# A change to a kernel

A Trainium2 kernel in Tile for eight cores. Each change is traced through the code before it is run; then its result is given, and at the end why.

## The inputs

From the reference program:

~~~python
D_MODEL = 1024
BATCH = 1
SEQ = 512
DEPTH = 2
N_A_LAYERS = DEPTH // 2
N_B_LAYERS = DEPTH - N_A_LAYERS
S5_GROUP = 16
S5_GROUPS = D_MODEL // S5_GROUP
S5_STATE = 64
DT_MIN = 1e-3
DT_MAX = 1e-1
LAMBDA_RE_MAX = -1e-4
HEAD_DIM = 64
N_Q_HEADS = D_MODEL // HEAD_DIM
N_KV_HEADS = 4
Q_PER_KV = N_Q_HEADS // N_KV_HEADS
WINDOW = 128
BLOCK = 128
D_FF = 4 * D_MODEL
NORM_EPS = 1e-5
kernel_name = "yoco_s5_swa_sink_hybrid"
_drawn_inputs = setup_float32
def setup_float32(seed: int = 0) -> dict:
    key = jax.random.key(0)
    ks = jax.random.split(key, 26)
    f32 = jnp.float32
    nrm = lambda k, shape, s: jax.random.normal(k, shape, f32) * s
    G, P, GC, D = S5_GROUPS, S5_STATE, S5_GROUP, D_MODEL
    HQ = N_Q_HEADS * HEAD_DIM
    HKV = N_KV_HEADS * HEAD_DIM
    x = jax.random.normal(ks[0], (BATCH, SEQ, D), f32)
    norm_mix = 1.0 + nrm(ks[1], (DEPTH, D), 0.02)
    norm_mlp = 1.0 + nrm(ks[2], (DEPTH, D), 0.02)
    norm_kv = 1.0 + nrm(ks[3], (D,), 0.02)
    norm_final = 1.0 + nrm(ks[4], (D,), 0.02)
    s5_a_re = -0.5 + nrm(ks[5], (N_A_LAYERS, G, P), 0.01)
    s5_a_im = (jnp.pi * jnp.arange(P, dtype=f32))[None, None, :] + nrm(ks[6], (N_A_LAYERS, G, P), 0.01)
    s5_log_dt = jax.random.uniform(ks[7], (N_A_LAYERS, G), f32, math.log(DT_MIN), math.log(DT_MAX))
    s5_b_re = nrm(ks[8], (N_A_LAYERS, G, P, GC), (2.0 * GC) ** -0.5)
    s5_b_im = nrm(ks[9], (N_A_LAYERS, G, P, GC), (2.0 * GC) ** -0.5)
    s5_c_re = nrm(ks[10], (N_A_LAYERS, G, GC, P), P ** -0.5)
    s5_c_im = nrm(ks[11], (N_A_LAYERS, G, GC, P), P ** -0.5)
    s5_d = nrm(ks[12], (N_A_LAYERS, D), 1.0)
    s5_w_glu = nrm(ks[13], (N_A_LAYERS, D, 2 * D), D ** -0.5)
    s5_b_glu = nrm(ks[14], (N_A_LAYERS, 2 * D), 0.01)
    w_kv = nrm(ks[15], (D, 2 * HKV), D ** -0.5)
    b_kv = nrm(ks[16], (2 * HKV,), 0.01)
    w_q = nrm(ks[17], (N_B_LAYERS, D, HQ), D ** -0.5)
    b_q = nrm(ks[18], (N_B_LAYERS, HQ), 0.01)
    sinks = nrm(ks[19], (N_B_LAYERS, N_Q_HEADS), 0.5)
    w_o = nrm(ks[20], (N_B_LAYERS, HQ, D), HQ ** -0.5)
    b_o = nrm(ks[21], (N_B_LAYERS, D), 0.01)
    w_mlp_in = nrm(ks[22], (DEPTH, D, D_FF), D ** -0.5)
    w_mlp_out = nrm(ks[23], (DEPTH, D_FF, D), D_FF ** -0.5)
    return {"x": x, "norm_mix": norm_mix, "norm_mlp": norm_mlp, "norm_kv": norm_kv,
            "norm_final": norm_final, "s5_a_re": s5_a_re, "s5_a_im": s5_a_im,
            "s5_log_dt": s5_log_dt, "s5_b_re": s5_b_re, "s5_b_im": s5_b_im,
            "s5_c_re": s5_c_re, "s5_c_im": s5_c_im, "s5_d": s5_d, "s5_w_glu": s5_w_glu,
            "s5_b_glu": s5_b_glu, "w_kv": w_kv, "b_kv": b_kv, "w_q": w_q, "b_q": b_q,
            "sinks": sinks, "w_o": w_o, "b_o": b_o, "w_mlp_in": w_mlp_in,
            "w_mlp_out": w_mlp_out}
def setup_float32(seed=0):
    import zlib
    import numpy as np
    out = dict(_drawn_inputs(seed))
    spreads = {}
    factors = {'norm_mix': 6.371,
     'norm_kv': 8.0,
     'norm_final': 8.074,
     's5_a_re': 64.0,
     's5_b_glu': 8.0,
     'b_kv': 46.775,
     'b_q': 8.0,
     'sinks': 64.0,
     'b_o': 46.278}
    for name, (base, spread) in spreads.items():
        noise = np.random.default_rng([zlib.crc32(name.encode()), seed]).standard_normal(out[name].shape)
        drawn = base * np.exp(spread * noise) if base else spread * noise
        out[name] = __import__('jax').numpy.asarray(drawn.astype(out[name].dtype))
    for name, factor in factors.items():
        out[name] = (out[name] * factor).astype(out[name].dtype)
    return out
def setup_inputs():
    return {k: jnp.asarray(v).astype(jnp.bfloat16) for k, v in setup_float32(0).items()}
~~~

## The kernel

This version passes the check below.

~~~python
import numpy as np
import ml_dtypes
import concourse.bass as bass
from concourse import mybir
from concourse.kernels.custom_comms.operand import get_peer_info
from concourse.libnrt import PhysicalAddress, logical_to_physical_core_id
BF = mybir.dt.bfloat16
F32 = mybir.dt.float32
H16 = mybir.dt.float16
ALU = mybir.AluOpType
ACTF = mybir.ActivationFunctionType
AX = mybir.AxisListType
ALL = ("core_a", "core_b", "hbm")
G8 = [list(range(8))]
ENG3 = {mybir.EngineType.PE, mybir.EngineType.DVE, mybir.EngineType.Activation}
MAGIC = 12582912.0
EPS = 1e-5
TWO_PI = 6.2831853
def input_shard_spec():
    return {
        "s5_a_re": (None, ALL, None),
        "s5_a_im": (None, ALL, None),
        "s5_log_dt": (None, ALL),
        "s5_b_re": (None, ALL, None, None),
        "s5_b_im": (None, ALL, None, None),
        "s5_c_re": (None, ALL, None, None),
        "s5_c_im": (None, ALL, None, None),
        "s5_d": (None, ALL),
        "w_mlp_in": (None, None, ALL),
        "w_mlp_out": (None, ALL, None),
    }
def _consts():
    bf = ml_dtypes.bfloat16
    ident = np.eye(128, dtype=np.float32).astype(bf)
    fc = np.zeros((128, 78), np.float32)
    fc[:, 0:9] = np.arange(9)
    fc[:64, 9], fc[64:, 9] = .25, .5
    fc[:64, 10], fc[64:, 10] = .5, .75
    fc[:, 11] = .25
    fc[:64, 12], fc[64:, 12] = 1., -1.
    fc[:, 13] = TWO_PI * fc[:, 12]
    fc[:, 14:78] = np.arange(64)
    i = np.arange(64)[:, None]
    j = np.arange(192)[None, :]
    diff = i + 128 - j
    band = (diff >= 0) & (diff < 128)
    masks = np.zeros((8, 128, 192), np.float32)
    for r in range(8):
        ok = band & (64 * r - 128 + j >= 0)
        m = np.where(ok, 0.0, 1e30)
        masks[r] = np.concatenate([m, m], axis=0)
    return ident, fc, masks.reshape(1024, 192).astype(bf)
def kernel(tc, ins, outs):
    nc = tc.nc
    v_, s_, g_, t_, sy = nc.vector, nc.scalar, nc.gpsimd, nc.tensor, nc.sync
    out = outs[0]
    ident_np, fc_np, mask_np = _consts()
    ident_d = nc.inline_tensor(ident_np, name="c_ident")
    fc_d = nc.inline_tensor(fc_np, name="c_fc")
    mask_d = nc.inline_tensor(mask_np, name="c_mask")
    def bc(ap, axis, n):
        ap = ap.unsqueeze(axis)
        shp = list(ap.shape)
        shp[axis] = n
        return ap.to_broadcast(shp)
    def copyx(eng, o, i):
        if eng is s_:
            s_.copy(o, i)
        else:
            eng.tensor_copy(o, i)
    import contextlib
    with contextlib.ExitStack() as es:
        P = es.enter_context(tc.sbuf_pool(name="main", bufs=1))
        PS = es.enter_context(tc.psum_pool(name="ps", bufs=7))
        PZ = es.enter_context(tc.psum_pool(name="pz", bufs=1))
        def psum(shape, dt=F32, name="ps"):
            return PS.tile(shape, dt, tag="ps", name=name)
        def sb(shape, dt, name, tag=None):
            return P.tile(shape, dt, name=name, tag=tag or name)
        pid_s = sy.partition_id()
        pid_t = t_.partition_id()
        pid_v = v_.partition_id()
        x = ins["x"]
        X1 = sb([128, 4, 1024], BF, "X1", "big")
        ar = sb([16, 128], BF, "ar")
        dr = sb([8, 128], BF, "dr")
        ldt = sb([128, 8], BF, "ldt")
        ident = sb([128, 128], BF, "ident")
        fc = sb([128, 78], F32, "fc")
        Y = sb([128, 2, 8, 16], BF, "Y")
        Cn = sb([128, 2, 2, 64], BF, "Cn")
        sy.dma_start(out=ident[:], in_=ident_d[:, :])
        for i, nm in enumerate(["s5_a_re", "s5_a_im"]):
            sy.dma_start(out=ar[8 * i:8 * i + 8, :].rearrange("g (a p) -> g a p", a=2), in_=bc(ins[nm][0], 1, 2))
        sy.dma_start(out=ldt[:], in_=ins["s5_log_dt"][0].partition_broadcast(128))
        sy.dma_start(out=fc[:], in_=fc_d[:, :])
        xv = x[0].rearrange("(k t u) d -> t k u d", t=2, u=4)
        for i, nm in enumerate(["s5_c_re", "s5_c_im"]):
            sy.dma_start(out=Cn[:, i, :, :], in_=bc(ins[nm][0].rearrange("g c p -> (g c) p"), 1, 2))
        for q in range(2):
            for t2 in range(2):
                sy.dma_start(out=X1[64 * t2:64 * t2 + 64, 2 * q:2 * q + 2, :], in_=xv[t2][:, 2 * q:2 * q + 2, :])
        for i, nm in enumerate(["s5_b_re", "s5_b_im"]):
            for d in range(2):
                g_.dma_start(out=Y[64 * d:64 * d + 64, i, :, :], in_=ins[nm][0].rearrange("g p c -> p g c"))
        sy.dma_start(out=dr[:].rearrange("g (t c) -> g t c", t=8), in_=bc(ins["s5_d"][0].rearrange("(g c) -> g c", c=16), 1, 8))
        gm = sb([128, 128], BF, "gm")
        sy.dma_start(out=gm[:], in_=ins["norm_mix"][0, bass.ds(pid_s * 128, 128)].partition_broadcast(128))
        wglu = sb([128, 8, 2048], BF, "wglu", "W")
        xr = sb([64, 1024], BF, "xr")
        NV = 48
        vec = sb([NV, 128], BF, "vec")
        brow = sb([1, 3600], BF, "brow")
        mask = sb([128, 192], BF, "mask")
        rows = lambda ap: ap.rearrange("(m p) -> m p", p=128)
        small = [
            (xr[:], x[0, bass.ds(pid_s * 64, 64), :]),
            (brow[:, 0:2048], ins["s5_b_glu"][:, :]),
            (vec[8:24, :], ins["norm_mlp"][:, :].rearrange("l (m p) -> (l m) p", p=128)),
            (vec[0:8, :], rows(ins["norm_mix"][1])),
            (vec[24:32, :], rows(ins["norm_kv"][:])),
            (vec[32:40, :], rows(ins["b_o"][0])),
            (vec[40:48, :], rows(ins["norm_final"][:])),
        ]
        late_small = [
            (brow[:, 2048:2560], ins["b_kv"][:].unsqueeze(0)),
            (brow[:, 2560:3584], ins["b_q"][:, :]),
            (brow[:, 3584:3600], ins["sinks"][:, :]),
            (mask[:], mask_d[bass.ds(pid_s * 128, 128), :]),
        ]
        for kc in range(8):
            sy.dma_start(out=wglu[:, kc, :], in_=ins["s5_w_glu"][0, kc * 128:kc * 128 + 128, :])
            if kc < 7:
                sy.dma_start(out=small[kc][0], in_=small[kc][1])
        win, wout = [], []
        win0 = sb([128, 8, 512], BF, "win0")
        def load_in(l, wi, trig=None, qs=(0, 1)):
            for q in qs:
                d = sy.dma_start(out=wi[:, 4 * q:4 * q + 4, :],
                                 in_=ins["w_mlp_in"][l, 512 * q:512 * q + 512, :].rearrange("(a p) f -> p a f", p=128))
                if trig is not None:
                    after(d, trig)
            if qs[0] == 0:
                win.append(wi)
        def load_out(l, wo, trig, qs=(0, 1)):
            for q in qs:
                d = sy.dma_start(out=wo[:, 2 * q:2 * q + 2, :],
                                 in_=ins["w_mlp_out"][l, 256 * q:256 * q + 256, :].rearrange("(a p) f -> p a f", p=128))
                after(d, trig)
            if qs[0] == 0:
                wout.append(wo)
        load_in(0, win0, None, (0,))
        wkv = sb([128, 8, 512], BF, "wkv")
        def load_kv(k0, k1, trig=None):
            d = sy.dma_start(out=wkv[:, k0:k1, :], in_=ins["w_kv"][128 * k0:128 * k1, :].rearrange("(a p) f -> p a f", p=128))
            if trig is not None:
                after(d, trig)
        wq = sb([128, 8, 1024], BF, "wq")
        W2 = sb([128, 16384], BF, "W2", "W")
        wo_ = W2[:, 0:8192].rearrange("p (a f) -> p a f", a=8)
        def after(dma, trig):
            tc.add_manual_dep(dma.ins, trig.ins.name,
                              mybir.DependencyInfo(mybir.DependencyClass.Sync, mybir.DependencyReason.DATA), reason="pace")
        wqr = W2[:, 8192:16384].rearrange("p (a f) -> p a f", a=8)
        def load_q(q, trig):
            after(sy.dma_start(out=wqr[:, 2 * q:2 * q + 2, :],
                               in_=ins["w_q"][0, 256 * q:256 * q + 256, :].rearrange("(a p) f -> p a f", p=128)), trig)
        def load_o(q, trig):
            if True:
                after(sy.dma_start(out=wo_[:, 4 * q:4 * q + 4, :],
                                   in_=ins["w_o"][0, 512 * q:512 * q + 512, :].rearrange("(a p) f -> p a f", p=128)), trig)
        tt = lambda o, a, b, op: v_.tensor_tensor(out=o, in0=a, in1=b, op=op)
        gt = lambda o, a, b, op: g_.tensor_tensor(out=o, in0=a, in1=b, op=op)
        tw = sb([128, 4], F32, "tw")
        preload = lambda i, src, fn: s_.activation(tw[:, i:i + 1], src, fn, scale=0.0)
        ones = sb([128, 128], BF, "ones")
        hones = sb([128, 128], H16, "hones")
        id2 = sb([128, 64], H16, "id2")
        pz = PZ.tile([128, 512], F32, name="pz")
        def warm(n):
            for _ in range(n):
                t_.matmul(pz[:].rearrange("p (a b) -> p a b", a=4), lhsT=ident[:], rhs=bc(ones[:], 1, 4), start=True, stop=True)
        nh = sb([128, 4], F32, "nh")
        qp = sb([128, 1], F32, "qp")
        Az = sb([128, 8, 144], H16, "Az")
        Az2 = sb([128, 8, 128], H16, "Az2")
        Bp = sb([128, 8, 240], H16, "Bp")
        zc = sb([128, 8, 65], H16, "zc")
        zs = sb([128, 8, 65], H16, "zs")
        id16 = sb([128, 128], H16, "id16")
        swp = sb([128, 128], H16, "swp")
        kva = sb([128, 4, 10, 64], H16, "kva")
        s5 = tc.manual_schedule(engines=ENG3 | {mybir.EngineType.Pool})
        s5.__enter__()
        v_.memset(ones[:], 1.0)
        v_.memset(hones[:], 0.0)
        for h in range(2):
            v_.memset(hones[64 * h:64 * h + 64, 64 * h:64 * h + 64], 1.0)
        v_.memset(nh[:], -0.5)
        v_.memset(qp[:], TWO_PI / 4)
        v_.memset(Bp[:, :, 0:112], 0.0)
        v_.memset(Bp[:, :, 128:240], 0.0)
        v_.memset(zc[:, :, 0:1], 0.0)
        r8m = sb([128, 8, 64], F32, "r8m")
        v_.memset(r8m[:, :, 0:1], 0.0)
        v_.memset(zs[:, :, 0:1], 0.0)
        v_.tensor_copy(tw[:, 3:4], ones[:, bass.ds(pid_v, 1)])
        preload(0, ones[:, 0:1], ACTF.Exp)
        hT = sb([128, 8, 64], F32, "hT")
        jv, off, oc = fc[:, 0:9], fc[:, 9:11], fc[:, 11:12]
        sg, sg2, kk = fc[:, 12:13], fc[:, 13:14], fc[:, 14:78]
        dt = sb([128, 8], F32, "dt")
        s_.activation(dt[:], ldt[:], ACTF.Exp)
        pa = psum([128, 16], BF, "pa")
        t_.transpose(pa[:], ar[:], ident[0:16, 0:16])
        t_.matmul(pz[:, 0:16], lhsT=ident[:], rhs=ones[:, bass.ds(pid_t, 16)], start=True, stop=True)
        v_.tensor_copy(id16[:], ident[:])
        for h in range(2):
            v_.tensor_copy(id2[64 * h:64 * h + 64, :], id16[64 * h:64 * h + 64, 64 * h:64 * h + 64])
        v_.tensor_copy(swp[:, 0:64], id16[:, 64:128])
        v_.tensor_copy(swp[:, 64:128], id16[:, 0:64])
        lre = sb([128, 8], F32, "lre")
        aim = sb([128, 8], F32, "aim")
        dsk = sb([128, 8], F32, "dsk")
        red = sb([128, 8], F32, "red")
        f = sb([128, 8], F32, "f")
        f8 = sb([128, 2, 8], F32, "f8")
        mg = sb([128, 160], F32, "mg")
        an = sb([128, 160], F32, "an")
        rn = sb([128, 160], F32, "rn")
        lgj = lambda t: t[:, 0:144].rearrange("p (l g j) -> p l g j", l=2, g=8)
        jb = bc(bc(jv, 1, 2), 2, 8)
        v_.tensor_scalar(out=lre[:], in0=pa[:, 0:8], scalar1=-1e-4, scalar2=None, op0=ALU.min)
        v_.tensor_copy(aim[:], pa[:, 8:16])
        tt(red[:], lre[:], dt[:], ALU.mult)
        v_.scalar_tensor_tensor(out=f[:], in0=aim[:], scalar=0.15915494309189535, in1=dt[:], op0=ALU.mult, op1=ALU.mult)
        v_.tensor_scalar(out=f8[:, 0], in0=f[:], scalar1=8.0, scalar2=None, op0=ALU.mult)
        v_.tensor_scalar(out=f8[:, 1], in0=f8[:, 0], scalar1=MAGIC, scalar2=MAGIC, op0=ALU.add, op1=ALU.subtract)
        tt(f8[:, 0], f8[:, 0], f8[:, 1], ALU.subtract)
        a2 = sb([128, 8, 64], F32, "a2")
        rc = sb([128, 512], F32, "rc")
        rs_ = sb([128, 512], F32, "rs_")
        a2f = a2[:].rearrange("p g k -> p (g k)")
        gt(a2[:], bc(kk, 1, 8), bc(f8[:, 0], 2, 64), ALU.mult)
        tt(lgj(mg), jb, bc(bc(red[:], 1, 2), 3, 9), ALU.mult)
        v_.tensor_copy(mg[:, 144:160].rearrange("p (a g) -> p a g", a=2), bc(red[:], 1, 2))
        s_.activation(mg[:], mg[:], ACTF.Exp)
        preload(1, mg[:, 0:1], ACTF.Sin)
        g_.tensor_copy(r8m[:, :, 1:64], bc(lgj(mg)[:, 0, :, 8], 2, 63))
        ss = sb([128, 4], F32, "ss")
        junk = sb([128, 1024], BF, "junk", "part0")
        def square(u):
            s_.activation(junk[:], X1[:, u, :], ACTF.Square, accum_out=ss[:, u:u + 1])
        tt(lgj(an), jb, bc(bc(f[:], 1, 2), 3, 9), ALU.mult)
        tt(lgj(an), lgj(an), bc(bc(off, 2, 8), 3, 9), ALU.add)
        v_.tensor_scalar(out=an[:, 144:152], in0=f[:], scalar1=0.25, scalar2=None, op0=ALU.add)
        v_.tensor_copy(an[:, 152:160], f[:])
        v_.tensor_scalar(out=rn[:], in0=an[:], scalar1=MAGIC, scalar2=MAGIC, op0=ALU.add, op1=ALU.subtract)
        tt(an[:], an[:], rn[:], ALU.subtract)
        s_.activation(an[:], an[:], ACTF.Sin, scale=TWO_PI)
        ka = sb([128, 6, 8], F32, "ka")
        tt(ka[:, 0], lre[:], lre[:], ALU.mult)
        tt(ka[:, 1], aim[:], aim[:], ALU.mult)
        tt(ka[:, 0], ka[:, 0], ka[:, 1], ALU.add)
        v_.reciprocal(ka[:, 0], ka[:, 0])
        v_.tensor_scalar(out=rs_[:], in0=a2f, scalar1=MAGIC, scalar2=MAGIC, op0=ALU.add, op1=ALU.subtract)
        tt(rs_[:], a2f, rs_[:], ALU.subtract)
        pc = psum([128, 2, 128], BF, "pc")
        for i in range(2):
            t_.transpose(pc[:, i, :], Cn[:, i].rearrange("p a b -> p (a b)"), ident[:])
        pdk = psum([128, 8], BF, "pdk")
        t_.transpose(pdk[:], dr[:], ident[0:8, 0:8])
        CT = sb([128, 2, 8, 16], BF, "CT")
        for u in range(4):
            square(u)
            if u == 0:
                s_.copy(CT[:].rearrange("p a g c -> p a (g c)"), pc[:])
        s_.copy(dsk[:], pdk[:])
        s_.activation(rc[:], rs_[:], ACTF.Abs)
        s_.activation(rs_[:], rs_[:], ACTF.Sin, scale=sg2)
        s_.activation(rc[:], rc[:], ACTF.Sin, scale=-TWO_PI, bias=qp[:])
        L = sb([128, 160], F32, "L")
        tt(L[:], an[:], mg[:], ALU.mult)
        Lv = lgj(L)
        c1, s1 = L[:, 144:152], L[:, 152:160]
        Am = sb([128, 8, 9, 16], H16, "Am")
        At = sb([128, 8, 9, 16], H16, "At")
        stt = v_.scalar_tensor_tensor
        stt(out=ka[:, 1], in0=c1, scalar=-1.0, in1=lre[:], op0=ALU.add, op1=ALU.mult)
        tt(ka[:, 2], s1, aim[:], ALU.mult)
        stt(out=ka[:, 4], in0=c1, scalar=-1.0, in1=aim[:], op0=ALU.add, op1=ALU.mult)
        tt(ka[:, 3], s1, lre[:], ALU.mult)
        tt(ka[:, 1], ka[:, 1], ka[:, 2], ALU.add)
        tt(ka[:, 3], ka[:, 3], ka[:, 4], ALU.subtract)
        stt(out=ka[:, 4], in0=ka[:, 1], scalar=sg, in1=ka[:, 0], op0=ALU.mult, op1=ALU.mult)
        stt(out=ka[:, 5], in0=ka[:, 3], scalar=sg, in1=ka[:, 0], op0=ALU.mult, op1=ALU.mult)
        E = sb([128, 2, 8, 8], F32, "E")
        Et = sb([128, 2, 8, 8], F32, "Et")
        kb = lambda i: bc(bc(ka[:, i], 1, 2), 3, 8)
        Lr = Lv[:, :, :, 7::-1]
        tt(E[:], Lr, kb(4), ALU.mult)
        tt(Et[:], Lr, kb(5), ALU.mult)
        tt(E[:, 0], E[:, 0], Et[:, 1], ALU.add)
        tt(E[:, 1], E[:, 1], Et[:, 0], ALU.subtract)
        VT = sb([128, 8, 8, 16], H16, "VT")
        Vt = sb([128, 8, 8, 16], H16, "Vt", "part3")
        tt(Vt[:], bc(Y[:, 1], 2, 8), bc(E[:, 1], 3, 16), ALU.mult)
        tt(VT[:], bc(Y[:, 0], 2, 8), bc(E[:, 0], 3, 16), ALU.mult)
        tt(VT[:], VT[:], Vt[:], ALU.add)
        rsx = sb([128, 4], F32, "rsx")
        gt(At[:], bc(CT[:, 1], 2, 9), bc(Lv[:, 1], 3, 16), ALU.mult)
        g_.tensor_scalar(out=ss[:], in0=ss[:], scalar1=1.0 / 1024, scalar2=EPS, op0=ALU.mult, op1=ALU.add)
        gt(rsx[:], ss[:], nh[:], ALU.pow)
        gt(Am[:], bc(CT[:, 0], 2, 9), bc(Lv[:, 0], 3, 16), ALU.mult)
        for i in range(10):
            t_.matmul(pz[:].rearrange("p (a b) -> p a b", a=4), lhsT=CT[:, 0].rearrange("p g c -> p (g c)"), rhs=bc(ones[:], 1, 4), start=True, stop=True)
        pv_ = psum([128, 8, 128], H16, "pv")
        for g in range(8):
            t_.transpose(pv_[:, g, :], VT[:, g].rearrange("p t c -> p (t c)"), id16[:])
        V = sb([128, 8, 128], H16, "V")
        for h in range(2):
            s_.copy(V[:, 4 * h:4 * h + 4], pv_[:, 4 * h:4 * h + 4])
        rh = sb([128, 2, 512], H16, "rh")
        s_.copy(rh[:, 0], rc[:])
        s_.copy(rh[:, 1], rs_[:])
        preload(2, rc[:, 0:1], ACTF.Gelu_apprx_tanh)
        warm(4)
        un = sb([128, 8, 4, 16], H16, "un")
        for u in range(4):
            stt(out=un[:, :, u, :], in0=X1[:, u, bass.ds(pid_v * 128, 128)].rearrange("p (g c) -> p g c", c=16),
                scalar=rsx[:, u:u + 1], in1=gm[:].rearrange("p (g c) -> p g c", c=16), op0=ALU.mult, op1=ALU.mult)
        pu = psum([128, 8, 64], H16, "pu")
        for g in range(8):
            for t2 in range(2):
                h = slice(64 * t2, 64 * t2 + 64)
                t_.transpose(pu[h, g, :], un[h, g].rearrange("p u c -> p (u c)"), id16[h, h])
        U = sb([128, 8, 64], H16, "U")
        azv = Az[:].rearrange("p g (j c) -> p g j c", c=16)
        gt(azv[:, 0:4], Am[:, 0:4], At[:, 0:4], ALU.add)
        v_.tensor_copy(U[:], pu[:])
        tt(azv[:, 4:8], Am[:, 4:8], At[:, 4:8], ALU.add)
        Ud = sb([128, 8, 64], H16, "Ud")
        gt(Ud[:], U[:], bc(dsk[:], 2, 64), ALU.mult)
        p1 = psum([128, 8, 64], F32, "p1")
        p2 = psum([128, 8, 64], F32, "p2")
        for g in range(8):
            t_.matmul(p1[:, g, :], lhsT=V[:, g, :], rhs=U[:, g, :], start=True, stop=True)
        for g in range(8):
            t_.matmul(p2[0:64, g, :], lhsT=V[:, g, 64:128], rhs=U[:, g, :], start=True, stop=True)
            t_.matmul(p2[64:128, g, :], lhsT=V[:, g, 0:64], rhs=U[:, g, :], start=True, stop=True)
        v_.tensor_copy(Bp[:, :, 112:128], VT[:, :, 7, :])
        w1 = sb([128, 512], H16, "w1")
        w2 = sb([128, 512], H16, "w2")
        tt(w1[:], p1[:].rearrange("p g k -> p (g k)"), rc[:], ALU.mult)
        tt(w2[:], p2[:].rearrange("p g k -> p (g k)"), rs_[:], ALU.mult)
        tt(w1[:], w1[:], w2[:], ALU.add)
        z = sb([128, 512], H16, "z")
        v_.tensor_tensor_scan(out=z[:], data0=r8m[:].rearrange("p g k -> p (g k)"), data1=w1[:], initial=0.0,
                              op0=ALU.mult, op1=ALU.add)
        tt(zc[:, :, 1:65], z[:].rearrange("p (g k) -> p g k", g=8), rh[:, 0].rearrange("p (g k) -> p g k", g=8), ALU.mult)
        tt(zs[:, :, 1:65], z[:].rearrange("p (g k) -> p g k", g=8), rh[:, 1].rearrange("p (g k) -> p g k", g=8), ALU.mult)
        MT = sb([128, 8, 128], H16, "MT")
        for q in (1, 0):
            ps2 = psum([128, 4, 128], F32, "ps2")
            t_.matmul(ps2[:], lhsT=swp[:], rhs=Az[:, 4 * q:4 * q + 4, 16:144], start=True, stop=True)
            s_.copy(Az2[:, 4 * q:4 * q + 4, :], ps2[:])
            pm = psum([128, 4, 128], F32, "pm")
            for g4 in range(4):
                g = 4 * q + g4
                for tp in range(8):
                    t_.matmul(pm[:, g4, 16 * tp:128], lhsT=Bp[:, g, 112 - 16 * tp:240 - 16 * tp],
                              rhs=Az[:, g, 0:128 - 16 * tp], start=(tp == 0), stop=(tp == 7), skip_group_check=True)
            s_.copy(MT[:, 4 * q:4 * q + 4, :], pm[:])
        py = psum([128, 4, 128], F32, "py")
        terms = [(lambda g: Ud[:, g, :], lambda g: id16[:]), (lambda g: zc[:, g, 0:64], lambda g: Az[:, g, 16:144]),
                 (lambda g: zs[:, g, 0:64], lambda g: Az2[:, g]), (lambda g: U[:, g, :], lambda g: MT[:, g, :])]
        for i, (lt, rt_) in enumerate(terms):
            for g4 in range(4):
                for gh in range(2):
                    g = gh * 4 + g4
                    t_.matmul(py[64 * gh:64 * gh + 64, g4, :], lhsT=lt(g), rhs=rt_(g), start=(i == 0 and g4 == 0), stop=(i == 3),
                              skip_group_check=True)
        yg = sb([128, 8, 4, 16], H16, "yg")
        s_.activation(yg[:].rearrange("p t g c -> p g t c"), py[:].rearrange("p g (t c) -> p g t c", c=16), ACTF.Gelu_apprx_tanh)
        ysb = sb([128, 8, 64], H16, "ysb")
        yv = ysb[:].rearrange("p s (k t) -> p t (s k)", t=8)
        for b in range(2):
            pt = psum([128, 4, 64], H16, f"pt{b}")
            for t in range(4 * b, 4 * b + 4):
                for gh in range(2):
                    h = slice(64 * gh, 64 * gh + 64)
                    t_.transpose(pt[h, t - 4 * b, :], yg[h, t].rearrange("p g c -> p (g c)"), id16[h, h])
            copyx(s_ if b == 0 else v_, yv[:, 4 * b:4 * b + 4, :], pt[:])
        px = psum([128, 8, 64], BF, "px")
        for m in range(8):
            t_.transpose(px[:, m, :], xr[:, 128 * m:128 * m + 128], ident[0:64, 0:64])
        s_.copy(hT[:], px[:])
        pvec = psum([128, NV], BF, "pvec")
        t_.transpose(pvec[:], vec[0:NV, :], ident[0:NV, 0:NV])
        vc = sb([128, NV], F32, "vc")
        s_.copy(vc[:], pvec[:])
        gmix1, gmlp, gkv, bo, gfin = vc[:, 0:8], [vc[:, 8:16], vc[:, 16:24]], vc[:, 24:32], vc[:, 32:40], vc[:, 40:48]
        s5.__exit__(None, None, None)
        ya = sb([128, 8, 64], H16, "ya")
        with tc.collective(replica_groups=G8, shared_outs=[ya[:]], sems=1) as cc:
            n = cc.remote_dma_broadcast_einops(ya[:], ysb[:], remote_sem=cc.sems[0], rearrange="R p S f -> S p R f")
            trig = cc.last_trigger
            cc.wait_inc(cc.sems[0], n, acquire=[ya[:]])
        for _ in range(5):
            t_.matmul(pz[:], lhsT=id16[:], rhs=ysb[:].rearrange("p a b -> p (a b)"), start=True, stop=True)
        load_in(0, win0, trig, (1,))
        load_kv(2, 4, trig)
        sqs = sb([128, 8, 64], BF, "sqs")
        class Stats:
            def __init__(self):
                self.ps = psum([128, 64], F32, "pms")
            def piece(self, m0, m1):
                self.square(m0, m1)
                self.sum(m0, m1)
            def square(self, m0, m1):
                s_.activation(sqs[:, m0:m1], hT[:, m0:m1], ACTF.Square)
            def sum(self, m0, m1):
                for m in range(m0, m1):
                    t_.matmul(self.ps[:], lhsT=ones[:], rhs=sqs[:, m, :], start=(m == 0), stop=(m == 7))
            def done(self):
                ms = P.tile([128, 64], F32, name="ms", tag="ms", bufs=2)
                v_.tensor_scalar(out=ms[:], in0=self.ps[:], scalar1=1.0 / 1024, scalar2=EPS, op0=ALU.mult, op1=ALU.add)
                return ms
        def mlp(l, produce, post, loads=None, late=None, more=lambda i: None, perm=lambda kc: None, mid=lambda trig: None):
            hg = P.tile([128, 4, 2, 64], H16, name=f"hg{l}", tag="hg")
            ag = [P.tile([128, 8, 2, 64], H16, name=f"ag{l}{q}", tag=f"ag{q}") for q in range(4)]
            with tc.collective(replica_groups=G8, shared_outs=[a[:] for a in ag], sems=4) as cc:
                for q in range(4):
                    produce(q)
                    tt(hg[:, q], hT[:, 2 * q:2 * q + 2, :], bc(gmlp[l][:, 2 * q:2 * q + 2], 2, 64), ALU.mult)
                    n = cc.remote_dma_broadcast_einops(ag[q][:], hg[:, q], remote_sem=cc.sems[q], repeat="R p k f -> S p R k f")
                    cc.wait_inc(cc.sems[q], n, acquire=[ag[q][:]])
                    if q == 2:
                        trig = cc.last_trigger
            if loads:
                loads(trig, cc.last_trigger)
            st = Stats()
            for q in range(4):
                st.square(2 * q, 2 * q + 2)
            if l == 0:
                preload(3, sqs[:, 7, 0:1], ACTF.Sqrt)
            act = [P.tile([128, 512], BF, name=f"act{l}{m}", tag=f"act{m}") for m in range(4)]
            pu_ = [psum([128, 512], F32, f"up{l}{m}") for m in range(4)]
            for q in range(4):
                order = [(k, m) for k in range(2) for m in range(4)] if q < 3 else [(k, m) for m in range(4) for k in range(2)]
                for k, m in order:
                    t_.matmul(pu_[m][:].rearrange("p (r t) -> p r t", r=8), lhsT=win[l][:, 2 * q + k, 128 * m:128 * m + 128],
                              rhs=ag[q][:, :, k, :], start=(q == 0 and k == 0), stop=(q == 3 and k == 1))
            man = tc.manual_schedule(engines=ENG3)
            man.__enter__()
            rms = sb([128, 64], F32, f"rms{l}")
            for m in range(4):
                rl = P.tile([128, 512], H16, name="rl", tag="rl", bufs=2)
                s_.activation(rl[:], pu_[m][:], ACTF.Relu)
                tt(act[m][:], rl[:], rl[:], ALU.mult)
            st.sum(0, 8)
            blocks = ((0, 3), (3, 5), (5, 7), (7, 8))
            part = [P.tile([128, b1 - b0, 512], BF, name=f"part{l}{b0}", tag=f"part{b0}") for b0, b1 in blocks]
            red_ = [P.tile([128, 8, b1 - b0, 64], BF, name=f"red{l}{b0}", tag=f"red{b0}") for b0, b1 in blocks]
            with tc.collective(replica_groups=G8, shared_outs=[r[:] for r in red_], sems=4) as cc:
                for n2, (b0, b1) in enumerate(blocks):
                    for n in range(b0, b1):
                        for c0, c1 in ((0, 512),) if n < 7 else ((0, 256), (256, 512)):
                            pd = psum([128, c1 - c0], F32, "pd")
                            for m in range(4):
                                t_.matmul(pd[:], lhsT=wout[l][:, m, 128 * n:128 * n + 128], rhs=act[m][:, c0:c1], start=(m == 0), stop=(m == 3))
                            copyx(s_ if n % 2 and c1 != 256 else v_, part[n2][:, n - b0, c0:c1], pd[:])
                        perm(n)
                        if n == 0:
                            v_.reciprocal(rms[:], st.done()[:])
                    k = cc.remote_dma_broadcast_einops(red_[n2][:], part[n2][:], remote_sem=cc.sems[n2],
                                                       rearrange="R p n (S t) -> S p R n t")
                    cc.wait_inc(cc.sems[n2], k, acquire=[red_[n2][:]])
                    if n2 == 0:
                        mid(cc.last_trigger)
                trig = cc.last_trigger
            if late:
                late(trig)
            psm = {}
            def total(*pieces):
                m0, m1 = blocks[pieces[0]][0], blocks[pieces[-1]][1]
                psm[m0] = psum([128, m1 - m0, 64], F32, "psm")
                for n2 in pieces:
                    b0, b1 = blocks[n2]
                    for r in range(8):
                        t_.matmul(psm[m0][:, b0 - m0:b1 - m0], lhsT=ident[:], rhs=red_[n2][:, r], start=(r == 0), stop=(r == 7))
            def apply(m0, m1):
                tm = P.tile([128, m1 - m0, 64], F32, name="tm", tag="tm", bufs=2)
                tt(tm[:], psm[m0][:], bc(rms[:], 1, m1 - m0), ALU.mult)
                tt(hT[:, m0:m1, :], hT[:, m0:m1, :], tm[:], ALU.add)
                post[0](m0, m1)
            total(0, 1)
            total(2)
            apply(0, 5)
            post[1](0, 5)
            apply(5, 7)
            total(3)
            more(0)
            apply(7, 8)
            post[1](5, 7)
            more(1)
            post[1](7, 8)
            man.__exit__(None, None, None)
        th = sb([128, 8, 64], F32, "th")
        def glu(q):
            sl = slice(2 * q, 2 * q + 2)
            pgat = psum([128, 2, 64], F32, "pgat")
            pval = psum([128, 2, 64], F32, "pval")
            for pp, off in ((pgat, 1024), (pval, 0)):
                for i in range(2):
                    c = off + 128 * (2 * q + i)
                    t_.matmul(pp[:, i, :], lhsT=brow[0:1, c:c + 128], rhs=ones[0:1, 0:64], start=(i == 0), stop=False, skip_group_check=True)
                for i in range(2):
                    c = off + 128 * (2 * q + i)
                    for kc in range(8):
                        t_.matmul(pp[:, i, :], lhsT=wglu[:, kc, c:c + 128], rhs=ya[:, kc, :],
                                  start=False, stop=(kc == 7), skip_group_check=True)
            s_.activation(th[:, sl], pgat[:], ACTF.Tanh, scale=0.5)
            v_.scalar_tensor_tensor(out=th[:, sl], in0=th[:, sl], scalar=1.0, in1=pval[:], op0=ALU.add, op1=ALU.mult)
            v_.scalar_tensor_tensor(out=hT[:, sl], in0=th[:, sl], scalar=0.5, in1=hT[:, sl], op0=ALU.mult, op1=ALU.add)
        hk = sb([128, 8, 64], H16, "hk")
        hq = sb([128, 8, 64], H16, "hq")
        at = {}
        def kv_scale(m0, m1):
            tt(hk[:, m0:m1], hT[:, m0:m1], bc(gkv[:, m0:m1], 2, 64), ALU.mult)
            if m0 == 0:
                at["st"] = Stats()
                at["pk"] = psum([128, 4, 64], F32, "pk")
            at["st"].square(m0, m1)
        def kv_mm(m0, m1):
            pk = at["pk"]
            for kc in range(m0, m1):
                for m in range(4):
                    t_.matmul(pk[:, m, :], lhsT=wkv[:, kc, 128 * m:128 * m + 128], rhs=hk[:, kc, :],
                              start=(m == 0 and kc == 0), stop=False, skip_group_check=True)
            at["st"].sum(m0, m1)
        def q_hn(m0, m1):
            sl = slice(m0, m1)
            tt(hq[:, sl], hT[:, sl], bc(gmix1[:, sl], 2, 64), ALU.mult)
        def q_kc(kc):
            if kc == 0:
                at["pq"] = psum([128, 2, 4, 64], F32, "pq")
            for m in range(8):
                t_.matmul(at["pq"][:, m // 4, m % 4, :], lhsT=wq[:, kc, 128 * m:128 * m + 128], rhs=hq[:, kc, :],
                          start=(m == 0 and kc == 0), stop=False, skip_group_check=True)
        def q_more(i):
            if i == 0:
                q_hn(0, 4)
            else:
                for kc in range(2):
                    q_kc(kc)
        bq = sb([1, 8, 128], BF, "bq")
        pair = lambda ap: ap.rearrange("p (a r m d) -> p a m r d", a=2, r=2, m=4)
        unpair = lambda ap: ap.rearrange("p (a m r d) -> p a m r d", a=2, r=2, m=4)
        m8 = sb([128, 8, 194], BF, "m8")
        def mid_loads(trig, last):
            load_out(0, sb([128, 4, 1024], BF, "wout0"), trig)
            for q in range(4):
                load_q(q, trig)
            for o, i in late_small:
                after(sy.dma_start(out=o, in_=i), trig)
            load_kv(0, 2, trig)
            load_kv(4, 6, trig)
            for kc in range(2):
                after(g_.tensor_copy(unpair(wq[:, kc, :]), pair(wqr[:, kc, :])), last)
        def late_work(trig):
            load_o(0, trig)
            psk = psum([128, 8], F32, "psk")
            for h in range(2):
                t_.matmul(psk[64 * h:64 * h + 64, :], lhsT=ones[0:1, 0:64],
                          rhs=brow[0:1, 3584:3600].rearrange("o (m r) -> r o m", r=2)[h], start=True, stop=True)
            g_.tensor_copy(m8[:, :, 0:192], bc(mask[:], 1, 8))
            g_.memset(m8[:, :, 193:194], 1e30)
            s_.mul(m8[:, :, 192], psk[:], -1.0)
            s_.copy(unpair(bq[:].rearrange("p m d -> p (m d)")), pair(brow[:, 2560:3584]))
        def perm_q(n):
            if n < 6:
                copyx(v_ if n % 2 else s_, unpair(wq[:, n + 2, :]), pair(wqr[:, n + 2, :]))
        mlp(0, glu, (kv_scale, kv_mm), mid_loads, late_work, q_more, perm_q,
            lambda trig: load_kv(6, 8, trig))
        pk = at["pk"]
        man = tc.manual_schedule(engines=ENG3)
        man.__enter__()
        ms = at["st"].done()
        rt = sb([128, 64], F32, "rt")
        s_.activation(rt[:], ms[:], ACTF.Sqrt)
        irs = sb([1, 64], H16, "irs")
        s_.copy(irs[:], rt[0:1, :])
        rs = sb([128, 64], F32, "rs")
        v_.reciprocal(rs[:], rt[:])
        for m in range(4):
            t_.matmul(pk[:, m, :], lhsT=brow[0:1, 2048 + 128 * m:2176 + 128 * m], rhs=irs[:], start=False, stop=True, skip_group_check=True)
        kvm = sb([128, 4, 64], H16, "kvm")
        tt(kvm[:], pk[:], bc(rs[:], 1, 4), ALU.mult)
        g_.memset(kva[:, :, 0:2, :], 0.0)
        with tc.collective(replica_groups=G8, shared_outs=[kva[:]], sems=1) as cc:
            n = cc.remote_dma_broadcast_einops(kva[:, :, 2:10, :], kvm[:], remote_sem=cc.sems[0], repeat="R p m f -> S p m R f")
            trig = cc.last_trigger
            cc.wait_inc(cc.sems[0], n, acquire=[kva[:]])
        load_o(1, trig)
        load_in(1, W2[:, 8192:12288].rearrange("p (a f) -> p a f", a=8), trig)
        load_out(1, W2[:, 12288:16384].rearrange("p (a f) -> p a f", a=4), trig)
        preload(1, rt[:, 0:1], ACTF.Exp)
        qT = sb([128, 2, 4, 64], H16, "qT")
        q_hn(4, 8)
        for kc in range(2, 8):
            q_kc(kc)
        pq = at["pq"]
        for m in range(8):
            t_.matmul(pq[:, m // 4, m % 4, :], lhsT=bq[0:1, m, :], rhs=irs[:], start=False, stop=True, skip_group_check=True)
        kw = sb([128, 2, 3, 64], H16, "kw")
        psc, nm, pr, dn, dg = {}, {}, {}, {}, {}
        vw1 = sb([128, 2, 128], H16, "vw1")
        vw2 = sb([128, 2, 128], H16, "vw2")
        def scores(jj):
            for c, j in ((0, 2 * jj), (0, 2 * jj + 1), (1, 2 * jj), (1, 2 * jj + 1)):
                hh = slice(64 * (j % 2), 64 * (j % 2) + 64)
                t_.matmul(psc[j][:, c, 0:192], lhsT=qT[hh, j // 2, 2 * c:2 * c + 2, :].rearrange("p a t -> p (a t)"),
                          rhs=kw[hh, j // 2].rearrange("p s t -> p (s t)"), start=False, stop=True, skip_group_check=True)
        def smax(j):
            nm[j] = sb([128, 2], F32, f"nm{j}")
            v_.tensor_reduce(out=nm[j][:], in_=psc[j][:], axis=AX.X, op=ALU.min)
            pr[j] = sb([128, 2, 194], H16, f"pr{j}")
            dn[j] = sb([128, 2], F32, f"dn{j}")
            for c in range(2):
                s_.activation(pr[j][:, c, :], psc[j][:, c, :], ACTF.Exp, bias=nm[j][:, c:c + 1], scale=-1.0,
                              accum_out=dn[j][:, c:c + 1])
        def snorm(j):
            v_.reciprocal(dn[j][:], dn[j][:])
            dg[j] = sb([128, 2, 64], H16, f"dg{j}")
            gt(dg[j][:], bc(id2[:], 1, 2), bc(dn[j][:], 2, 64), ALU.mult)
        pps, pos, p1s, p2s = {}, {}, {}, {}
        def ptrans(j):
            pp = pps[j] = psum([128, 2, 2, 128], H16, f"pp{j}")
            for c in range(2):
                t_.transpose(pp[:, 0, c, :], pr[j][:, c, 0:128], id16[:])
                t_.transpose(pp[:, 1, c, :], pr[j][:, c, 64:192], id16[:])
        def pcopy(j, eng):
            pp = pps[j]
            p1s[j] = sb([128, 2, 128], H16, f"p1s{j}")
            p2s[j] = sb([128, 2, 128], H16, f"p2s{j}")
            v_.tensor_copy(p1s[j][:], pp[:, 0])
            copyx(eng, p2s[j][64:128], pp[64:128, 1])
        oT = sb([128, 8, 64], H16, "oT")
        def pv(j):
            pos[j] = psum([128, 2, 2, 64], F32, f"po{j}")
            po = pos[j][:, 0]
            vt, vs = j // 2, slice(64 * (j % 2), 64 * (j % 2) + 64)
            for k in range(2):
                for h2 in range(2):
                    hh = slice(64 * h2, 64 * h2 + 64)
                    w, p = (vw1[:, vt, vs], p1s[j][:, :, hh]) if k == 0 else (vw2[64:128, vt, vs], p2s[j][64:128, :, hh])
                    t_.matmul(po[hh], lhsT=w, rhs=p, start=(k == 0), stop=(k == 1), skip_group_check=True)
            t_.matmul(pos[j][:, 1], lhsT=hones[:], rhs=dg[j][:], start=True, stop=True)
        def pvc(j, eng=v_):
            rb = sb([128, 2, 64], F32, f"rb{j}")
            copyx(eng, rb[:], pos[j][:, 1])
            tt(oT[:, 2 * j:2 * j + 2, :], pos[j][:, 0], rb[:], ALU.mult)
        for j in range(4):
            psc[j] = psum([128, 2, 194], F32, f"sc{j}")
            t_.matmul(psc[j][:].rearrange("p c k -> p (c k)"), lhsT=ident[:], rhs=m8[:, 2 * j:2 * j + 2, :].rearrange("p c k -> p (c k)"),
                      start=True, stop=False, skip_group_check=True)
        for jj in range(2):
            stt(out=qT[:, jj], in0=pq[:, jj], scalar=-0.125, in1=bc(rs[:], 1, 4), op0=ALU.mult, op1=ALU.mult)
        v_.tensor_copy(kw[:], kva[:, 0:2, bass.ds(pid_v, 3), :])
        for jj in range(2):
            scores(jj)
        pvt = psum([128, 2, 2, 128], H16, "pvt")
        for vt in range(2):
            t_.transpose(pvt[:, vt, 0, :], kva[:, 2 + vt, bass.ds(pid_t, 2), :].rearrange("p s j -> p (s j)"), id16[:])
            t_.transpose(pvt[:, vt, 1, :], kva[:, 2 + vt, bass.ds(pid_t + 1, 2), :].rearrange("p s j -> p (s j)"), id16[:])
        warm(4)
        smax(0)
        smax(1)
        v_.tensor_copy(vw1[:], pvt[:, :, 0, :])
        v_.tensor_copy(vw2[64:128], pvt[64:128, :, 1, :])
        ptrans(0)
        warm(1)
        smax(2)
        snorm(0)
        pcopy(0, s_)
        ptrans(1)
        pv(0)
        smax(3)
        snorm(1)
        pcopy(1, s_)
        pvc(0)
        ptrans(2)
        pv(1)
        snorm(2)
        pcopy(2, s_)
        pvc(1)
        ptrans(3)
        pv(2)
        snorm(3)
        pcopy(3, s_)
        pvc(2)
        warm(1)
        pv(3)
        pvc(3, s_)
        hb = sb([128, 8, 64], F32, "hb", "th")
        g_.tensor_tensor(out=hb[:], in0=hT[:], in1=bc(bo, 2, 64), op=ALU.add)
        preload(2, dn[3][:, 0:1], ACTF.Sqrt)
        man.__exit__(None, None, None)
        def oproj(q):
            po2 = psum([128, 2, 64], F32, "po2")
            for i in range(2):
                n = 2 * q + i
                for x_, m in enumerate(range(8)):
                    t_.matmul(po2[:, i, :], lhsT=wo_[:, m, 128 * n:128 * n + 128], rhs=oT[:, m, :], start=(x_ == 0), stop=(x_ == 7))
            tt(hT[:, 2 * q:2 * q + 2], hb[:, 2 * q:2 * q + 2], po2[:], ALU.add)
        hf = sb([128, 8, 64], H16, "hf")
        fin = {}
        def fin_scale(m0, m1):
            s_.activation(sqs[:, m0:m1], hT[:, m0:m1], ACTF.Square)
            tt(hf[:, m0:m1], hT[:, m0:m1], bc(gfin[:, m0:m1], 2, 64), ALU.mult)
        def fin_mm(m0, m1):
            if m0 == 0:
                fin["pfs"] = [psum([128, 1], F32, f"pfs{h}") for h in range(2)]
                fin["pf"] = [psum([128, 4, 128], H16, f"pf{h}") for h in range(2)]
            for m in range(m0, m1):
                for h in range(2):
                    t_.matmul(fin["pfs"][h][64 * h:64 * h + 64, :], lhsT=sqs[:, m, :], rhs=ones[:, 0:1], start=(m == 0), stop=(m == 7))
                h = m // 4
                t_.transpose(fin["pf"][h][64 * h:64 * h + 64, m % 4, :], hf[:, m, :], id16[:])
        og = sb([128, 8, 512], BF, "og", "big")
        mlp(1, oproj, (fin_scale, fin_mm), lambda trig, last: after(g_.memset(og[:], 0.0), last))
        rf = sb([128, 1], F32, "rf")
        for h in range(2):
            hh = slice(64 * h, 64 * h + 64)
            v_.tensor_scalar(out=rf[hh, :], in0=fin["pfs"][h][hh, :], scalar1=1.0 / 1024, scalar2=EPS, op0=ALU.mult, op1=ALU.add)
        s_.activation(rf[:], rf[:], ACTF.Sqrt)
        v_.reciprocal(rf[:], rf[:])
        of = sb([128, 512], BF, "of")
        for h in range(2):
            hh = slice(64 * h, 64 * h + 64)
            src = fin["pf"][h][hh].rearrange("p a b -> p (a b)")
            if h == 0:
                v_.tensor_scalar(out=of[hh], in0=src, scalar1=rf[hh], scalar2=None, op0=ALU.mult)
            else:
                s_.mul(of[hh], src, rf[hh])
        with tc.collective(replica_groups=G8, shared_outs=[og[:]], sems=4) as cc:
            for arm in tc.SwitchCoreId([mybir.EngineType.Pool]):
                rank = arm.logical % 8
                pa = lambda r: PhysicalAddress.from_phys(logical_to_physical_core_id(arm.logical - rank + r, arm.node_id_4), node_id=arm.node_id_4)
                to = get_peer_info(arm.pa, pa(0))
                for i in range(4):
                    sl = slice(32 * i, 32 * i + 32)
                    cc.remote_dma(og[sl, rank], of[sl], remote_sem=cc.sems[i], pid=to.peer_pid, routing_id=to.peer_routing_id,
                                  dma_engine_mask=to.peer_dma_mask)
                if rank == 0:
                    n = sum(get_peer_info(pa(r), pa(0)).peer_dma_mask.bit_count() for r in range(8))
                    for i in range(4):
                        cc.wait_inc(cc.sems[i], n, acquire=[og[32 * i:32 * i + 32]])
        for i in range(4):
            h, t0 = i // 2, 32 * (i % 2)
            (s_ if i % 2 else sy).dma_start(out=out[0].rearrange("(s t) f -> t s f", t=64)[t0:t0 + 32, :, 512 * h:512 * h + 512],
                                            in_=og[32 * i:32 * i + 32])
~~~

## The check

Each version is built for the chip and then run in the instruction-level simulator with its race detector on. The run must end, and the outputs must be finite and agree with the reference within bounds. A version can fail by a data race, a semaphore race, a deadlock, NaN or inf, wrong values, a read of memory that it has not written, or a refusal by the build. The simulator fills memory that was never written with NaN and refuses most reads of bytes that still belong to an earlier tile. Tile gives a tile its slot at its first write; tiles of one tag take their slots in the order in which the code first writes them, while other ready work may be reordered; a deadlock over slots is found when the kernel is built. The race detector takes semaphore waits and drains, with what follows from them, as order. Queue order serves between TensorE's matmuls and transposes, except in the row-tile case below; on another engine it does not order a compute instruction's write after an earlier compute instruction's read, whatever the distance. It also counts as data races, when nothing orders them, two engines on one PSUM bank and 32-partition quadrant, reads included; two matmuls from different row tiles of one tiling mode into one bank and quadrant; and two Pool instructions in which different Q7 cores both read or both write the same 16 partitions, the cores being counted from each operand's start partition. A wait on an engine's compute instruction covers its earlier compute instructions. Most reads of SBUF or PSUM bytes last written under another tensor's name are refused, padding included.

## Change 1, to the kernel above

~~~diff
--- before.py
+++ after.py
@@ -182,6 +182,7 @@
                 t_.matmul(pz[:].rearrange("p (a b) -> p a b", a=4), lhsT=ident[:], rhs=bc(ones[:], 1, 4), start=True, stop=True)
         nh = sb([128, 4], F32, "nh")
         qp = sb([128, 1], F32, "qp")
+        epst = sb([128, 1], F32, "epst")
         Az = sb([128, 8, 144], H16, "Az")
         Az2 = sb([128, 8, 128], H16, "Az2")
         Bp = sb([128, 8, 240], H16, "Bp")
@@ -198,6 +199,7 @@
             v_.memset(hones[64 * h:64 * h + 64, 64 * h:64 * h + 64], 1.0)
         v_.memset(nh[:], -0.5)
         v_.memset(qp[:], TWO_PI / 4)
+        v_.memset(epst[:], EPS)
         v_.memset(Bp[:, :, 0:112], 0.0)
         v_.memset(Bp[:, :, 128:240], 0.0)
         v_.memset(zc[:, :, 0:1], 0.0)
@@ -443,7 +445,7 @@
             for q in range(4):
                 st.square(2 * q, 2 * q + 2)
             if l == 0:
-                preload(3, sqs[:, 7, 0:1], ACTF.Sqrt)
+                s_.activation(tw[:, 3:4], sqs[:, 7, 0:1], ACTF.Ln, scale=0.0, bias=epst[:])
             act = [P.tile([128, 512], BF, name=f"act{l}{m}", tag=f"act{m}") for m in range(4)]
             pu_ = [psum([128, 512], F32, f"up{l}{m}") for m in range(4)]
             for q in range(4):
@@ -463,12 +465,22 @@
             part = [P.tile([128, b1 - b0, 512], BF, name=f"part{l}{b0}", tag=f"part{b0}") for b0, b1 in blocks]
             red_ = [P.tile([128, 8, b1 - b0, 64], BF, name=f"red{l}{b0}", tag=f"red{b0}") for b0, b1 in blocks]
             with tc.collective(replica_groups=G8, shared_outs=[r[:] for r in red_], sems=4) as cc:
+                def down(pd, n, m, c0, c1):
+                    t_.matmul(pd[:], lhsT=wout[l][:, m, 128 * n:128 * n + 128], rhs=act[m][:, c0:c1], start=(m == 0), stop=(m == 3))
+                first = [psum([128, 512], F32, "pd") for n in range(2)]
+                for ms_ in ((0, 1), (2,), (3,)):
+                    for n in range(2):
+                        for m in ms_:
+                            down(first[n], n, m, 0, 512)
                 for n2, (b0, b1) in enumerate(blocks):
                     for n in range(b0, b1):
                         for c0, c1 in ((0, 512),) if n < 7 else ((0, 256), (256, 512)):
-                            pd = psum([128, c1 - c0], F32, "pd")
-                            for m in range(4):
-                                t_.matmul(pd[:], lhsT=wout[l][:, m, 128 * n:128 * n + 128], rhs=act[m][:, c0:c1], start=(m == 0), stop=(m == 3))
+                            if n < 2:
+                                pd = first[n]
+                            else:
+                                pd = psum([128, c1 - c0], F32, "pd")
+                                for m in range(4):
+                                    down(pd, n, m, c0, c1)
                             copyx(s_ if n % 2 and c1 != 256 else v_, part[n2][:, n - b0, c0:c1], pd[:])
                         perm(n)
                         if n == 0:
@@ -489,22 +501,29 @@
                     b0, b1 = blocks[n2]
                     for r in range(8):
                         t_.matmul(psm[m0][:, b0 - m0:b1 - m0], lhsT=ident[:], rhs=red_[n2][:, r], start=(r == 0), stop=(r == 7))
-            def apply(m0, m1):
-                tm = P.tile([128, m1 - m0, 64], F32, name="tm", tag="tm", bufs=2)
-                tt(tm[:], psm[m0][:], bc(rms[:], 1, m1 - m0), ALU.mult)
-                tt(hT[:, m0:m1, :], hT[:, m0:m1, :], tm[:], ALU.add)
-                post[0](m0, m1)
+            tms = {}
+            def scale(m0, m1):
+                tms[m0] = P.tile([128, m1 - m0, 64], F32, name=f"tm{m0}", tag=f"tm{m0}")
+                tt(tms[m0][:], psm[m0][:], bc(rms[:], 1, m1 - m0), ALU.mult)
+            def add(m0, m1):
+                tt(hT[:, m0:m1, :], hT[:, m0:m1, :], tms[m0][:], ALU.add)
             total(0, 1)
             total(2)
-            apply(0, 5)
+            scale(0, 5)
+            scale(5, 7)
+            add(0, 5)
+            add(5, 7)
+            total(3)
+            post[0](0, 5)
+            scale(7, 8)
+            post[0](5, 7)
+            add(7, 8)
+            post[0](7, 8)
+            more(0)
             post[1](0, 5)
-            apply(5, 7)
-            total(3)
-            more(0)
-            apply(7, 8)
             post[1](5, 7)
+            post[1](7, 8)
             more(1)
-            post[1](7, 8)
             man.__exit__(None, None, None)
         th = sb([128, 8, 64], F32, "th")
         def glu(q):
@@ -539,9 +558,9 @@
                     t_.matmul(pk[:, m, :], lhsT=wkv[:, kc, 128 * m:128 * m + 128], rhs=hk[:, kc, :],
                               start=(m == 0 and kc == 0), stop=False, skip_group_check=True)
             at["st"].sum(m0, m1)
-        def q_hn(m0, m1):
+        def q_hn(m0, m1, f=tt):
             sl = slice(m0, m1)
-            tt(hq[:, sl], hT[:, sl], bc(gmix1[:, sl], 2, 64), ALU.mult)
+            f(hq[:, sl], hT[:, sl], bc(gmix1[:, sl], 2, 64), ALU.mult)
         def q_kc(kc):
             if kc == 0:
                 at["pq"] = psum([128, 2, 4, 64], F32, "pq")
@@ -550,7 +569,7 @@
                           start=(m == 0 and kc == 0), stop=False, skip_group_check=True)
         def q_more(i):
             if i == 0:
-                q_hn(0, 4)
+                q_hn(0, 4, gt)
             else:
                 for kc in range(2):
                     q_kc(kc)
@@ -586,13 +605,12 @@
         pk = at["pk"]
         man = tc.manual_schedule(engines=ENG3)
         man.__enter__()
-        ms = at["st"].done()
-        rt = sb([128, 64], F32, "rt")
-        s_.activation(rt[:], ms[:], ACTF.Sqrt)
+        lms = sb([128, 64], F32, "lms")
+        s_.activation(lms[:], at["st"].ps[:], ACTF.Ln, scale=1.0 / 1024, bias=epst[:])
         irs = sb([1, 64], H16, "irs")
-        s_.copy(irs[:], rt[0:1, :])
+        s_.activation(irs[:], lms[0:1, :], ACTF.Exp, scale=0.5)
         rs = sb([128, 64], F32, "rs")
-        v_.reciprocal(rs[:], rt[:])
+        s_.activation(rs[:], lms[:], ACTF.Exp, scale=-0.5)
         for m in range(4):
             t_.matmul(pk[:, m, :], lhsT=brow[0:1, 2048 + 128 * m:2176 + 128 * m], rhs=irs[:], start=False, stop=True, skip_group_check=True)
         kvm = sb([128, 4, 64], H16, "kvm")
@@ -605,7 +623,6 @@
         load_o(1, trig)
         load_in(1, W2[:, 8192:12288].rearrange("p (a f) -> p a f", a=8), trig)
         load_out(1, W2[:, 12288:16384].rearrange("p (a f) -> p a f", a=4), trig)
-        preload(1, rt[:, 0:1], ACTF.Exp)
         qT = sb([128, 2, 4, 64], H16, "qT")
         q_hn(4, 8)
         for kc in range(2, 8):
@@ -705,7 +722,6 @@
         pvc(3, s_)
         hb = sb([128, 8, 64], F32, "hb", "th")
         g_.tensor_tensor(out=hb[:], in0=hT[:], in1=bc(bo, 2, 64), op=ALU.add)
-        preload(2, dn[3][:, 0:1], ACTF.Sqrt)
         man.__exit__(None, None, None)
         def oproj(q):
             po2 = psum([128, 2, 64], F32, "po2")
@@ -733,9 +749,8 @@
         rf = sb([128, 1], F32, "rf")
         for h in range(2):
             hh = slice(64 * h, 64 * h + 64)
-            v_.tensor_scalar(out=rf[hh, :], in0=fin["pfs"][h][hh, :], scalar1=1.0 / 1024, scalar2=EPS, op0=ALU.mult, op1=ALU.add)
-        s_.activation(rf[:], rf[:], ACTF.Sqrt)
-        v_.reciprocal(rf[:], rf[:])
+            s_.activation(rf[hh, :], fin["pfs"][h][hh, :], ACTF.Ln, scale=1.0 / 1024, bias=epst[hh, :])
+        s_.activation(rf[:], rf[:], ACTF.Exp, scale=-0.5)
         of = sb([128, 512], BF, "of")
         for h in range(2):
             hh = slice(64 * h, 64 * h + 64)
~~~

### Trace

1. Hunks in order.
 - `epst` is a new [128,1] F32 tile in `main`.
 - `v_.memset(epst[:], EPS)` is added in the `s5` block.
 - The Sqrt preload into `tw[:, 3:4]` becomes an Ln with `scale=0.0, bias=epst[:]`.
 - In the down projection, `first` holds two `pd` tiles (tag "ps") opened ahead; m runs (0,1), then 2, then 3 over n=0,1.
 - `apply` splits into `scale` and `add`; tag "tm" with bufs=2 becomes `tm0`, `tm5`, `tm7`; `total`, `post` and `more` are reordered.
 - `q_hn` takes an op function, and its first half goes to Pool through `gt`.
 - The kv norm becomes Ln and two Exps: `lms` replaces `rt`, and `ms` from `done()` goes.
 - Two preloads go.
 - The final norm becomes Ln on two halves and one Exp.

2. `epst`. The writer is `v_.memset(epst[:], EPS)` in the first manual block. The readers are the Ln preload in `mlp(0,...)`, the kv Ln, and the final Ln halves. All come later in code, and Tile draws the dependency. Each bias is a per-partition [P,1] operand in SBUF, which the Trainium skill's ScalarE page allows. `epst[hh, :]` has the same 64 partitions as its input and output. Closed.

3. Ln preload. Its source is `sqs[:, 7, 0:1]`, written by `st.square(6, 8)` for q=3 just before. The argument is 0·sqs + 1e-5, so the result is about -11.5, finite. It lands in `tw[:, 3:4]`, which nothing reads. Had the bias been left out, the value would be ln(0) = -inf; the bias closes that.

4. PSUM slots at `first`. The pool has bufs=7, and `pz` is its own pool. First writes in `mlp` run `up0..up3` (4), then `pms` at `st.sum(0, 8)` (5), then `first[0]` (6) and `first[1]` (7). Question: is an eighth bank needed before anything can be released? `act[m]` needs only the Relu of `pu_[m]`, which ACT reaches before any `copyx` in code order. The first eighth tile is `pd` for n=2. By then all four `pu_` have been read by the Relus, whose results the m=3 matmuls already need. The earlier tenants are the `pgat`/`pval` tiles for l=0, and the `po2` tiles and the last attention tiles for l=1; each is read by work that feeds the `hg` on which `ag` and the up matmuls depend. No cycle.

5. Accumulation order in `first`. For n=0: m=0 with start, m=1; for n=1: m=0 with start, m=1; then m=2 on each; then m=3 with stop on each. Each tile is [128,512] F32 = 2048 bytes, one full bank. The PSUM page of the Trainium skill has `first_mm` clear only the bank it writes, so interleaving two groups in two banks loses nothing. The start of `first[1]` does not touch `first[0]`. Both sums have all four m. Closed.

6. The loop over blocks. For n=0 and 1, `c0,c1 = 0,512`, so `pd = first[n]` has the right width, and both n are in block (0,3). For n=2 to 6, `pd` is fresh with four m. For n=7 there are two 256-wide tiles. The arguments of `down` are explicit, so no late binding changes n, m or columns. At n=0 `rms` is computed from `st.done()`, whose `pms` was finished by `st.sum(0, 8)` earlier on PE. `wout[l]` is appended in `mid_loads` or after the kv collective, before its use.

7. `scale`/`add`. `scale(0,5)` reads `psm[0]`, written by `total(0,1)`; its width is 5·64 F32 = 1280 bytes. `scale(5,7)` reads `psm[5]` from `total(2)`. `scale(7,8)` stands after `total(3)`, which creates `psm[7]`. No lookup fails. Does each `post[0]` follow its `add`? `add(0,5)` and `add(5,7)` precede `post[0](0,5)` and `post[0](5,7)`; `add(7,8)` precedes `post[0](7,8)`. Every chunk of hT is updated once before it is squared or scaled.

8. Tags and space. "tm" took 2·1280 = 2560 bytes per partition; the three new tags take 1280+512+256 = 2048. `lms` replaces `rt` at equal size and `epst` is small. The space shrinks. The second `mlp` reuses `tm0` after its reader `add` has finished, so one buffer suffices.

9. PSUM in the tail, l=0. `psk` is freed by `s_.mul`. The tail tiles in first-write order are `psm0`, `psm5`, `psm7`, `pk`, `pms`, `pq`: six. The move of `more(1)` only puts `pq` last. Then four `sc` tiles follow. With `pk`, `pms` and `pq` live that makes seven, and the `psm` banks were freed by `scale`. `pvt` is next, by which time `kvm` and Ln have released `pk` and `pms`; both precede `kva`, which `pvt` reads.

10. PSUM in the tail, l=1. `fin_mm(0,5)` opens `pfs0`, `pfs1`, `pf0`, `pf1`. With the three `psm` that is seven. `psm0` and `psm5` are consumed by `scale` on DVE ahead of any post, so no wait turns back on PE. `total(3)` depends on the remote block 3, sent from copies that stand earlier on DVE and ACT. No cycle.

11. `post[1]` order. The calls are (0,5), (5,7), (7,8), so `start` at m=0 and `stop` at m=7 of the statistics and the `pk` start come first and last as needed. `more(0)` precedes `more(1)`, and `q_kc(0)`, `q_kc(1)` read `hq[:, 0:2]` from the Pool write. Later kc=2..7 read `hq[:, 2:8]`, with 4..7 from `q_hn(4, 8)` on DVE.

12. Pool `q_hn`. Its inputs `hT` and `gmix1` (in `vc`) are in SBUF and its output is `hq`, so no PSUM operand reaches Pool. All start at partition 0, so the Q7 cores keep their own 16 partitions. Could Pool's queue block a send? The op waits on `add(0,5)`, which behind `scale(5,7)` needs remote blocks 0 to 2 only. Even placed before the block 3 trigger, it would delay that trigger, not wait for it. Closed.

13. kv norm. `Ln(ps/1024 + EPS)` is ln(ms). `Exp(0.5·)` gives the root for `irs`, `Exp(-0.5·)` its inverse for `rs`. The bias row is multiplied by `irs` and later by `rs`, which cancels as intended. The argument is a positive mean square plus EPS. By the ScalarE page, the exp error of some hundred ULP is far under fp16 rounding. `rt` and `ms` have no remaining reader: the preload on `rt[:, 0:1]` is removed.

14. Final norm. The two Ln halves read `pfs[h][hh, :]`, the quadrants that `fin_mm` writes; both halves of `rf` are written before the Exp over 128 partitions. The in-place Exp is ordered by Tile. `of` then multiplies by `rf`, now 1/sqrt(ms+EPS). The removed `reciprocal` is covered by `scale=-0.5`.

15. Weighing. No fault was found. The riskiest new access is the pair of early `first` tiles taking the sixth and seventh PSUM slots; it closes on the Relu reads `s_.activation(rl[:], pu_[m][:], ACTF.Relu)`, which free four banks before n=2. What remains is doubt about Pool placement by the scheduler. The forecast is a pass.

Verdict before the run: it passes the check (chance of passing: 87 in 100).

### Result

The version passed the check.

## Why change 1 passed

A near version produced NaN or inf:

~~~text
concourse.bass_interp.WorkerFailure: Worker process crashed during simulation: 1 (exit code 1), 2 (exit code 1), 3 (exit code 1), 4 (exit code 1), 5 (exit code 1), 6 (exit code 1), 7 (exit code 1), 8 (exit code 1)
Worker 1 raised bass_rust.NonfiniteError: dt.bfloat16@sqs_541_set+448:[[512, 128], [1, 1]]_acted has 128 nonfinite elements, 100%
(The other workers' errors are in this exception's `raised`, and on stderr.)
~~~

From that version to this one:

~~~diff
--- before.py
+++ after.py
@@ -446,5 +446,5 @@
                 st.square(2 * q, 2 * q + 2)
             if l == 0:
-                preload(3, sqs[:, 7, 0:1], ACTF.Ln)
+                s_.activation(tw[:, 3:4], sqs[:, 7, 0:1], ACTF.Ln, scale=0.0, bias=epst[:])
             act = [P.tile([128, 512], BF, name=f"act{l}{m}", tag=f"act{m}") for m in range(4)]
             pu_ = [psum([128, 512], F32, f"up{l}{m}") for m in range(4)]
~~~

The easiest place to break is the Ln call that replaces the Sqrt preload. By the Trainium skill's ScalarE page an ACTIVATE computes `func(scale * in + bias)`. With `scale=0.0` the data drops out and the argument is the bias alone. The helper `preload` passes `scale=0.0` and no bias, so the near version's `preload(3, sqs[:, 7, 0:1], ACTF.Ln)` takes ln(0), which is -inf on every partition.

The message fits: it names `sqs` at element 448, which is 7·64, with 128 partitions and one column, `_acted`, 128 nonfinite elements, 100%. The error printed is worker 1's; all eight workers crashed. The earlier `preload` calls with Exp, Sin and Gelu, and the old Sqrt, are finite at 0; Ln is the one that is not.

This version writes `s_.activation(tw[:, 3:4], sqs[:, 7, 0:1], ACTF.Ln, scale=0.0, bias=epst[:])`. `v_.memset(epst[:], EPS)` has filled the tile in the `s5` block, so the argument is 1e-5 and the result about -11.5. Nothing reads `tw[:, 3:4]` afterwards, so the value only has to be finite. The later Ln calls also carry `epst` as bias and read sums of squares, which `scale=1.0 / 1024` makes mean squares. The rule comes from that page and the code; the message confirms a nonfinite result on every partition.

On a chip. No chip run of this version is shown, and a pass in the simulator leaves that open.

The trace in hindsight. The forecast was right. Step 3 decided it: it worked out 0·sqs + 1e-5, about -11.5, and said that without the bias the value would be -inf; the near version's run reports a nonfinite result at that call. Step 15 ranked the early `first` tiles above it as the riskiest access.

Step 9 is false in "The move of `more(1)` only puts `pq` last": `pq` was already the last of the six to be first written. What moved in that order is `psm7`, now ahead of `pk` and `pms`, because `post[1](0, 5)` follows `total(3)`.

The pass settles the doubt in step 15 about Pool placement for this build.

To carry over. When a dummy activation with `scale=0.0` is switched to another function, evaluate that function at the bias alone: Ln needs a positive bias, written before the call if it is a tile like `epst`, even where the result is never read.
